# A change to a kernel

A Trainium2 kernel in Tile. Each change is traced through the code before it is run; then its result is given, and at the end why.

## The inputs

From the reference program:

~~~python
D_MODEL = 1024
BATCH = 1
SEQ = 1024
DEPTH = 2
GRID_W = 64
CTX_LEN = 256
HEAD_DIM = 64
D_CONV = 512
CONV_K = 31
NA_HEADS = 8
NA_MAX_ROWS = 8
NA_COLS = 16
WA_HEADS = 8
WA_KV_HEADS = 2
WA_WINDOW = 128
WA_BLOCK = 128
ROPE_BASE = 10000.0
EPS = 1e-6
D_NA = NA_HEADS * HEAD_DIM
D_WA = WA_HEADS * HEAD_DIM
D_WA_KV = WA_KV_HEADS * HEAD_DIM
SPLIT_SIZES = (2 * D_CONV, D_CONV, D_NA, D_NA, D_NA, D_NA, D_WA, D_WA_KV, D_WA_KV, D_WA, 3 * D_MODEL)
D_IN = sum(SPLIT_SIZES)
SPLIT_POINTS = tuple(int(v) for v in np.cumsum(SPLIT_SIZES)[:-1])
SPLIT_STARTS = (0,) + SPLIT_POINTS
kernel_name = 'hybrid_conv_natten_swa_prefix_dit_block'
_drawn_inputs = setup_inputs
def setup_inputs(seed: int = 0) -> dict:
    key = jax.random.key(seed)
    ks = jax.random.split(key, 24)
    L = DEPTH
    def nrm(k, shape, s):
        return jax.random.normal(k, shape, jnp.float32) * s
    return {
        'x': nrm(ks[0], (BATCH, SEQ, D_MODEL), 1.0),
        'c': nrm(ks[1], (BATCH, D_MODEL), 1.0),
        'ctx': nrm(ks[2], (BATCH, CTX_LEN, D_MODEL), 1.0),
        'c_ctx': nrm(ks[3], (D_MODEL,), 1.0),
        'norm_g': 1.0 + nrm(ks[4], (L, D_MODEL), 0.02),
        'w_ada': nrm(ks[5], (L, D_MODEL, 3 * D_MODEL), 0.5 * D_MODEL ** -0.5),
        'b_ada': nrm(ks[6], (L, 3 * D_MODEL), 0.02),
        'w_in': nrm(ks[7], (L, D_MODEL, D_IN), D_MODEL ** -0.5),
        'conv_w': nrm(ks[8], (L, CONV_K, D_CONV), CONV_K ** -0.5),
        'conv_b': nrm(ks[9], (L, D_CONV), 0.02),
        'cln_g': 1.0 + nrm(ks[10], (L, D_CONV), 0.02),
        'cln_b': nrm(ks[11], (L, D_CONV), 0.02),
        'w_proj_a': nrm(ks[12], (L, D_CONV, D_MODEL), D_CONV ** -0.5),
        'na_q_norm': 1.0 + nrm(ks[13], (L, HEAD_DIM), 0.02),
        'na_k_norm': 1.0 + nrm(ks[14], (L, HEAD_DIM), 0.02),
        'na_rpb': nrm(ks[15], (L, NA_HEADS, 2 * NA_MAX_ROWS - 1, 2 * NA_COLS - 1), 0.1),
        'w_proj_b': nrm(ks[16], (L, D_NA, D_MODEL), D_NA ** -0.5),
        'wa_q_norm': 1.0 + nrm(ks[17], (L, HEAD_DIM), 0.02),
        'wa_k_norm': 1.0 + nrm(ks[18], (L, HEAD_DIM), 0.02),
        'wa_sink': nrm(ks[19], (L, WA_HEADS), 1.0),
        'w_proj_c': nrm(ks[20], (L, D_WA, D_MODEL), D_WA ** -0.5),
        'w_o': nrm(ks[21], (L, D_MODEL, D_MODEL), D_MODEL ** -0.5),
    }
def setup_inputs(seed=0):
    import zlib
    import numpy as np
    out = dict(_drawn_inputs(seed))
    spreads = {}
    factors = {'ctx': 4.247,
     'norm_g': 8.0,
     'b_ada': 5.991,
     'conv_b': 8.0,
     'cln_g': 8.0,
     'cln_b': 8.0,
     'na_q_norm': 8.0,
     'na_k_norm': 8.0,
     'na_rpb': 8.0,
     'wa_q_norm': 8.0,
     'wa_k_norm': 8.0,
     'wa_sink': 8.0}
    for name, (base, spread) in spreads.items():
        noise = np.random.default_rng([zlib.crc32(name.encode()), seed]).standard_normal(out[name].shape)
        drawn = base * np.exp(spread * noise) if base else spread * noise
        out[name] = jnp.asarray(drawn.astype(out[name].dtype))
    for name, factor in factors.items():
        out[name] = (out[name] * factor).astype(out[name].dtype)
    return out
~~~

## The kernel

This version passes the check below. Parts that the changes do not touch are left out, as marked.

~~~python
from contextlib import ExitStack
import numpy as np
import concourse.bass as bass
import concourse.tile as tile
from concourse import mybir
from concourse._compat import with_exitstack
F32 = mybir.dt.float32
F32R = mybir.dt.float32r
I32 = mybir.dt.int32
AF = mybir.ActivationFunctionType
ALU = mybir.AluOpType
AX = mybir.AxisListType
PSUM = bass.MemoryType.PSUM
DRAM = bass.MemoryType.DRAM
L = 2
D = 1024
S = 1024
NC = 256
T = S + NC
EPS = 1e-6
NEG = -3.0e38
FILL_NS = 2150.0
KC = 8
UW = 384
UC = 320
TAPS = 31
CPAD = 15
COL0 = (0, 8, 24, 32)
GROUPS = ((0, 512), (512, 512), (1024, 256))
# ... lines 30 to 39 left out
):
# ... lines 41 to 43 left out
    const = ctx.enter_context(tc.tile_pool(name="const", bufs=1))
    hpool = ctx.enter_context(tc.tile_pool(name="hpool", bufs=1))
    ps_mm = ctx.enter_context(tc.tile_pool(name="ps_mm", bufs=2, space=PSUM))
    ps_s = ctx.enter_context(tc.tile_pool(name="ps_s", bufs=1, space=PSUM))
    ps_t = ctx.enter_context(tc.tile_pool(name="ps_t", bufs=1, space=PSUM))
    ps_pv = ctx.enter_context(tc.tile_pool(name="ps_pv", bufs=1, space=PSUM))
    ps_tr = ctx.enter_context(tc.tile_pool(name="ps_tr", bufs=1, space=PSUM))
    dram = ctx.enter_context(tc.tile_pool(name="dram", bufs=1, space=DRAM))
    ident = const.tile([128, 128], F32, name="ident")
    nc.sync.dma_start(out=ident, in_=ident_in)
    ones = const.tile([128, 128], F32, name="ones")
    nc.vector.memset(ones, 1.0)
    mask_t = const.tile([128, 896], F32, name="mask_t")
    nc.sync.dma_start(out=mask_t, in_=wa_mask)
    c_t = const.tile([128, KC, 2], F32, name="c_t")
    nc.sync.dma_start(out=c_t, in_=cc)
    sc_t = const.tile([128, KC, 2], F32, name="sc_t")
    nc.scalar.activation(sc_t, c_t, AF.Tanh, scale=0.5)
    nc.vector.tensor_scalar(sc_t, sc_t, 0.5, 0.5, ALU.mult, ALU.add)
    nc.vector.tensor_tensor(sc_t, sc_t, c_t, ALU.mult)
    x1_d = dram.tile([KC, 128, T], F32, name="x1_d")
    glu_d = dram.tile([4, 128, T], F32, name="glu_d")
    cv_d = dram.tile([4, 128, T], F32, name="cv_d")
    act_d = {br: dram.tile([4, 128, T], F32, name=f"act_{br}_d") for br in "abc"}
    v_d = [[dram.tile([T, 256 if u < 4 else 128], F32, name=f"v_d{l}{u}") for u in range(6)] for l in range(L)]
    qk_d = [[dram.tile([T, 256 if u < 4 else UC], F32, name=f"qk_d{l}{u}") for u in range(6)] for l in range(L)]
    def dump(name, ap):
        if dbg is not None and name in dbg:
            nc.sync.dma_start(out=dbg[name], in_=ap)
    def rsqrt(pool, v, y, tagp):
        shape = list(v.shape)
        a = pool.tile(shape, F32, tag=tagp + "_a", name=tagp + "_a")
        nc.vector.tensor_scalar(a.bitcast(I32), v.bitcast(I32), 1, None, ALU.logical_shift_right)
        nc.vector.tensor_scalar(y.bitcast(I32), a.bitcast(I32), -1, 0x5F3759DF - (1 << 31), ALU.mult, ALU.add)
        for _ in range(3):
            nc.vector.tensor_tensor(a, y, y, ALU.mult)
            nc.vector.scalar_tensor_tensor(a, a, 0.5, v, ALU.mult, ALU.mult)
            nc.vector.scalar_tensor_tensor(y, a, 1.5, y, ALU.subtract, ALU.mult)
    mods = []
    for l in range(L):
        m = const.tile([128, 24, 2], F32, name=f"mod{l}")
        mods.append(m)
# ... lines 86 to 92 stand in the diff
        ld("conv_w", conv_w[l], [128, 4, TAPS])
        ld("conv_b", conv_b[l], [128, 4])
# ... lines 95 to 101 stand in the diff
        n = nj * 128
        ps = ps_tr.tile([128, 512], F32, tag="tr", name="ada_ps")
        src = w_ada[l].rearrange("(k p) n -> p k n", p=128)
        for k0 in range(0, KC, 4):
            w = pool.tile([128, 4, n], F32, tag=tag, bufs=bufs, name="w_ada_t")
            nc.sync.dma_start(out=w, in_=src[:, k0:k0 + 4, j0 * 128:j0 * 128 + n])
            for k in range(4):
                nc.tensor.matmul(
                    ps[0:2, 0:n], lhsT=sc_t[:, k0 + k, :], rhs=w[:, k, :], start=(k0 + k == 0), stop=(k0 + k == KC - 1)
# ... lines 111 to 116 stand in the diff
        nc.vector.tensor_tensor(
            mods[l][:, j0:j0 + nj, :],
            pt[:, 0:2 * nj].rearrange("p (j c) -> p j c", c=2),
            lc["b_ada"][:, j0:j0 + nj, None].to_broadcast([128, nj, 2]),
            ALU.add,
        )
    def gain_cols(l, lc):
        g = const.tile([128, KC, 2], F32, tag="gcol", name=f"gcol{l}")
        nc.vector.scalar_tensor_tensor(
            g, mods[l][:, 8:16, :], 1.0, lc["norm_g"][:, :, None].to_broadcast([128, KC, 2]), ALU.add, ALU.mult
        )
        return g
    def split_tiles(gi):
        n = GROUPS[gi][1]
# ... lines 131 to 133 left out
    def build_h(l, gi, xt, g, pool):
        n = GROUPS[gi][1]
        ci = 1 if gi == 2 else 0
        ps = ps_tr.tile([128, 512], F32, tag="tr", name="ss_ps")
        for k in range(KC):
            sq = pool.tile([128, n], F32, tag="t", bufs=3, name="sq")
            nc.scalar.activation(sq, xt[:, k, :], AF.Square)
            nc.tensor.matmul(ps[:, 0:n], lhsT=ones, rhs=sq, start=(k == 0), stop=(k == KC - 1))
        v = pool.tile([128, n], F32, tag="t", bufs=3, name="var")
        nc.vector.tensor_scalar(v, ps[:, 0:n], 1.0 / D, EPS, ALU.mult, ALU.add)
        r = pool.tile([128, n], F32, tag="t", bufs=3, name="rstd")
        rsqrt(pool, v, r, "t")
        hh, hl = split_tiles(gi)
        for k in range(KC):
            nc.vector.tensor_tensor(xt[:, k, :], xt[:, k, :], r, ALU.mult)
            nc.gpsimd.tensor_scalar(
                xt[:, k, :], xt[:, k, :], g[:, k, ci:ci + 1], mods[l][:, k, ci:ci + 1], ALU.mult, ALU.add
            )
            nc.scalar.activation(hh[:, k, :], xt[:, k, :], AF.Copy)
            nc.vector.tensor_tensor(hl[:, k, :], xt[:, k, :], f32(hh[:, k, :]), ALU.subtract)
        return hh, hl
    def unit_weights(l, u, pa):
        ws = []
        for k in range(KC):
            raw = pa.tile([128, UW], F32, tag="ru", bufs=3, name="ru")
            nc.sync.dma_start(out=raw, in_=wU[l, u, :, k, :])
            w = pa.tile([128, 2, UW], F32R, tag="wu", bufs=8, name="wu")
            nc.scalar.activation(w[:, 0, :], raw, AF.Copy)
# ... lines 162 to 167 stand in the diff
        nqk = 64 * nh
        ws = unit_weights(l, u, pa)
        ss = st["pool"].tile([128, 10, 5], F32, tag="ss", bufs=3, name="ss")
        rstd = st["pool"].tile([128, 10, 5], F32, tag="rstd", bufs=4, name="rstd")
        if l > 0:
            nc.vector.memset(ss[:, 8:10, :], 1.0)
        for t in range(10):
# ... lines 175 to 177 left out
            ps = ps_mm.tile([128, 512], F32, tag="mm", name="u_ps")
            c0 = 0 if full else (128 if na else 256)
            for k in range(KC):
                for i, (a, b) in enumerate(((hh, 0), (hh, 1), (hl, 0))):
                    nc.tensor.matmul(
                        ps[:, c0:UW], lhsT=a[:, k, off * 128:(off + 1) * 128], rhs=ws[k][:, b, c0:UW],
                        start=(k == 0 and i == 0), stop=(k == KC - 1 and i == 2),
                    )
                if k < KC - 1:
                    yield 3 * max((UW - c0) / 2.4, 107)
            h0 = c0 // 64
            sq = pa.tile([128, UC], F32, tag="sq", bufs=1, name="usq")
            nc.scalar.activation(sq[:, c0:nqk], ps[:, c0:nqk], AF.Square)
            nc.vector.tensor_reduce(
                ss[:, t, h0:nh], sq[:, c0:nqk].rearrange("p (h d) -> p h d", d=64), AX.X, ALU.add
# ... lines 193 to 198 stand in the diff
            pv = ps[:, nqk:UW].rearrange("p (a d) -> p a d", d=64)
            nc.scalar.activation(vt[:, 0:nv, 0, :], pv, AF.Copy)
            nc.vector.tensor_tensor(vt[:, 0:nv, 1, :], pv, f32(vt[:, 0:nv, 0, :]), ALU.subtract)
            nc.sync.dma_start(
                out=v_d[l][u][t * 128:(t + 1) * 128, :],
                in_=f32(vt[:, 0:nv]).rearrange("p a b d -> p (a b d)"),
            )
            yield 3 * max((UW - c0) / 2.4, 107)
        var = st["pool"].tile([128, 10, 5], F32, tag="var", bufs=1, name="var")
        nc.vector.tensor_scalar(var[:, :, 0:nh], ss[:, :, 0:nh], 1.0 / 64, EPS, ALU.mult, ALU.add)
        rsqrt(st["pool"], var[:, :, 0:nh], rstd[:, :, 0:nh], "nwt")
        st[u] = rstd
    def transposed(src, col, gi):
        t0, nt = ((0, 4), (4, 4), (8, 2))[gi]
        ps = ps_tr.tile([128, 512], F32, tag="tr", name="t_ps")
        for j in range(nt):
            nc.tensor.transpose(ps[:, j * 128:(j + 1) * 128], src[:, t0 + j, col:col + 128], ident)
        return ps
    def build_q(l, src, col, half, na, pb, res):
        qt = pb.tile([128, T], F32R, tag="qst", bufs=2, name="qst")
        res.append(qt)
        for gi in range(3 if l == 0 else 2):
            o, n = GROUPS[gi]
            ps = transposed(src, col, gi)[64 * half:64 * half + 64, 0:n]
            hi, lo = qt[0:64, o:o + n], qt[64:128, o:o + n]
            if na and gi < 2:
                ps = ps.rearrange("p (r b c) -> p r b c", r=8, b=4)
                hi = hi.rearrange("p (b r c) -> p r b c", b=4, r=8)
                lo = lo.rearrange("p (b r c) -> p r b c", b=4, r=8)
            nc.scalar.activation(hi, ps, AF.Copy)
            nc.vector.tensor_tensor(lo, ps, f32(hi), ALU.subtract)
            yield
    def build_k(src, col, scale, pb, res):
        kh = pb.tile([128, T], F32R, tag="kh", bufs=2, name="kh")
        kl = pb.tile([128, T], F32R, tag="kl", bufs=2, name="kl")
        res.append((kh, kl))
        for gi in range(3):
            o, n = GROUPS[gi]
            ps = transposed(src, col, gi)
# ... lines 238 to 245 left out
    def na_build(l, head, st, lc, pb, hs):
        u, hd = head // 2, head % 2
        rstd = st[u]
        nqt = 10 if l == 0 else 8
        src = qk_d[l][u].rearrange("(t p) c -> p t c", p=128)
        ld = pb.tile([128, 10, 128], F32, tag="ld", bufs=1, name="ld")
        nc.sync.dma_start(out=ld[:, 0:nqt, 0:64], in_=src[:, 0:nqt, hd * 64:hd * 64 + 64])
        nc.sync.dma_start(out=ld[:, :, 64:128], in_=src[:, :, 128 + hd * 64:128 + hd * 64 + 64])
        nm = pb.tile([128, 10, 192], F32, tag="nm", bufs=1, name="nrm")
        nc.gpsimd.tensor_tensor(
            nm[:, 0:nqt, 0:64], ld[:, 0:nqt, 0:64], rstd[:, 0:nqt, hd:hd + 1].to_broadcast([128, nqt, 64]), ALU.mult
        )
        if nqt < 10:
            nc.gpsimd.memset(nm[:, nqt:10, 0:64], 0.0)
        nc.gpsimd.tensor_tensor(
            nm[:, :, 64:128], ld[:, :, 64:128], rstd[:, :, 2 + hd:3 + hd].to_broadcast([128, 10, 64]), ALU.mult
        )
        nc.gpsimd.tensor_scalar(nm[:, :, 128:192], nm[:, :, 64:128], 1.0, 1.0, ALU.mult, ALU.mult)
        vc = pb.tile([128, 2, 128], F32R, tag="vc", bufs=2, name="vc")
        vsrc = v_d[l][u][:, hd * 128:hd * 128 + 128]
        nc.sync.dma_start(out=f32(vc), in_=vsrc[S:T, :].rearrange("(t p) c -> p t c", p=128))
        yield
        res = []
        yield from build_k(nm, 64, lc["kg"], pb, res)
        yield from build_q(l, nm, 0, 0, True, pb, res)
        hs.update(kk=res[0], qt=res[1], vc=vc, vsrc=vsrc)
    def na_tiles(l, head, lc, pb, hs, bias_t):
        u, hd = head // 2, head % 2
        kk, qt, vc, vsrc = hs["kk"], hs["qt"], hs["vc"], hs["vsrc"]
        dst = act_d["b"][u][64 * hd:64 * hd + 64]
        for b in range(4):
            vp = pb.tile([128, 4, 128], F32R, tag="vp", bufs=2, name="vp")
            v4 = vsrc[0:S, :].rearrange("(r c) e -> r c e", c=64)
            for rg in range(4):
                nc.sync.dma_start(out=f32(vp[:, rg, :]), in_=v4[rg * 4:rg * 4 + 4, COL0[b]:COL0[b] + 32, :])
            pair = [None, dst[:, 0:S].rearrange("p (g x) -> p g x", g=2)[:, :, b * 128:(b + 1) * 128]]
            for g in range(2):
                def win(kt, g=g, b=b):
                    return kt[:, 0:S].rearrange("p (r c) -> p r c", c=64)[:, 4 * g:4 * g + 12, COL0[b]:COL0[b] + 32]
                vl = [vp[:, g + c, :] for c in range(3)] + [vc[:, c, :] for c in range(2)]
                bt = bias_t[g]
                nc.sync.dma_start(out=bt[:, 0:384], in_=na_bias[l, head, g * 4 + b])
                nc.gpsimd.tensor_scalar(bt[:, 0:384], bt[:, 0:384], -1.0, 1.0, ALU.mult, ALU.mult)
                yield Tile(qt, g * 512 + b * 128, kk, win, 384, bt, None, vl, pair, g, pb)
        if l == 0:
            pair = [None, dst[:, S:T].rearrange("p (g x) -> p g x", g=2)]
# ... lines 292 to 315 stand in the diff
        rstd = st[u]
        nqt = 10 if l == 0 else 8
        src = qk_d[l][u].rearrange("(t p) c -> p t c", p=128)
        if j == 0:
            ld = pb.tile([128, 10, 128], F32, tag="ld", bufs=1, name="ld")
            nc.sync.dma_start(out=ld[:, :, 0:64], in_=src[:, :, 256:320])
# ... lines 322 to 328 stand in the diff
            yield from build_k(nm, 0, -0.125, pb, res)
            st["kk"] = res[0]
            wv = pb.tile([128, 10, 128], F32R, tag="wv", bufs=1, name="wv")
            nc.sync.dma_start(out=f32(wv), in_=v_d[l][u].rearrange("(t p) c -> p t c", p=128))
            st["wv"] = wv
        if j % 2 == 0:
            ld = pb.tile([128, 10, 128], F32, tag="ld", bufs=1, name="ld")
            nc.sync.dma_start(out=ld[:, 0:nqt, :], in_=src[:, 0:nqt, j * 64:j * 64 + 128])
            nm = pb.tile([128, 10, 192], F32, tag="nm", bufs=1, name="nrm")
            v = nm[:, :, 0:128].rearrange("p t (h d) -> p t h d", d=64)
            lv = ld.rearrange("p t (h d) -> p t h d", d=64)
            for i in range(2):
                nc.gpsimd.tensor_tensor(
# ... lines 342 to 348 stand in the diff
        yield from build_q(l, st["nm"], 0, j % 2, False, pb, res)
        hs.update(kk=st["kk"], wv=st["wv"], qt=res[0])
    def wa_tiles(l, head, lc, pb, hs):
        kk, wv, qt = hs["kk"], hs["wv"], hs["qt"]
        dst = act_d["c"][head // 2][64 * (head % 2):64 * (head % 2) + 64]
        sink = lc["sink"][:, head:head + 1]
        for n2 in range(5 if l == 0 else 4):
            pair = [None, dst[:, n2 * 256:(n2 + 1) * 256].rearrange("p (g x) -> p g x", g=2)]
            for i in range(2):
# ... lines 358 to 371 left out
                yield Tile(
                    qt, n * 128, kk, win, w, bias, sink, [wv[:, c, :] for c in chunks], pair, i, pb, ctx_first=(n == 7)
                )
    class Tile:
        def __init__(self, qt, q0, kk, win, w, bias, sink, vlist, pair, idx, pb, ctx_first=False):
            self.qt, self.q0, self.kk, self.win, self.w, self.bias, self.sink = qt, q0, kk, win, w, bias, sink
# ... lines 378 to 380 left out
        def scores(self):
# ... lines 382 to 385 left out
            cx = 512 if not self.ctx_first else 0
            wo = 512 - w if not self.ctx_first else 256
            if w:
                for i, kt in enumerate(self.kk):
                    nc.tensor.matmul(sp[:, wo:wo + w], lhsT=q, rhs=self.win(kt), start=(i == 0), stop=(i == 1))
            for i, kt in enumerate(self.kk):
                nc.tensor.matmul(sp[:, cx:cx + 256], lhsT=q, rhs=kt[:, S:T], start=(i == 0), stop=(i == 1))
# ... lines 393 to 399 stand in the diff
                scalar=-NEG if self.sink is None else self.sink, op0=ALU.add, op1=ALU.min, accum_out=nm,
            )
            if self.sink is not None:
                n += 1
            self.den = pb.tile([128, 1], F32, tag="den", bufs=4, name="den")
            nc.scalar.activation(
                self.p[:, 0:n], self.p[:, 0:n], AF.Exp, bias=nm, scale=-1.0, accum_out=self.den
# ... lines 407 to 412 left out
        def turn(self):
# ... lines 414 to 420 left out
            nc.vector.tensor_tensor(self.pt[:, 0:nch, 1, :], tv, f32(self.pt[:, 0:nch, 0, :]), ALU.subtract)
        def values(self):
            if self.idx == 0:
                self.pair[0] = new_pv()
            pv = self.pair[0][:, self.idx].rearrange("p b c -> p (b c)")
            for c in range(self.nch):
                nc.tensor.matmul(
                    pv, lhsT=self.vlist[c], rhs=self.pt[:, c].rearrange("p i q -> p (i q)"),
# ... lines 429 to 432 left out
    def combine(pv, dst, pb):
        a = pb.tile([128, 2, 128], F32, tag="cb_a", bufs=1, name="cb_a")
        nc.scalar.activation(a, pv[:, :, 1, :], AF.Copy)
        b = pb.tile([128, 2, 128], F32, tag="cb_b", bufs=1, name="cb_b")
        nc.vector.tensor_tensor(b, pv[:, :, 0, :], a, ALU.add)
# ... lines 438 to 443 left out
        t = ps_pv.tile([128, 512], F32, tag="pv", name="pv")
# ... lines 445 to 447 left out
        raw = pw.tile([128, 4, 128], F32, tag="rf", bufs=3, name="rf")
        nc.sync.dma_start(out=raw[:, 0:n, :], in_=src)
        w = pw.tile([128, 4, 2, 128], F32R, tag="wf", bufs=4, name="wf")
# ... lines 451 to 455 left out
    def run(gen):
        for _ in gen:
            pass
    class Fill:
# ... lines 460 to 462 left out
        def add(self, name, gen):
            self.items.append((name, gen))
        def pull(self, ns):
            self.debt += ns
            while self.debt > 0 and self.items:
                self.step()
            if not self.items:
                self.debt = 0.0
# ... lines 471 to 475 left out
        def finish(self, name):
            while any(n == name for n, _ in self.items):
                self.step()
            self.debt = 0.0
    def product(w, hx, n, ps):
        hh, hl = hx
        kn = 4 * len(w)
        for k in range(kn):
            wt = w[k // 4]
            for i, (b, a) in enumerate(((0, hh), (0, hl), (1, hh))):
                nc.tensor.matmul(
                    ps[:, 0:n], lhsT=wt[:, k % 4, b, :], rhs=a[:, k, 0:n],
                    start=(k == 0 and i == 0), stop=(k == kn - 1 and i == 2),
                )
            if k < kn - 1:
                yield 3 * max(n / 2.4, 107)
# ... lines 492 to 499 left out
    def glu(l, c, h, pw, ngr):
        wv_ = load_block(wF[l, c], pw)
        wg_ = load_block(wF[l, 4 + c], pw)
        for gi in range(ngr):
            o, n = GROUPS[gi]
            pg = mm_tile("glu_g")
            yield from product(wg_, h[gi], n, pg)
            pvv = mm_tile("glu_v")
            yield from product(wv_, h[gi], n, pvv)
            t = pw.tile([128, 512], F32, tag="t", bufs=3, name="glu_t")
            nc.scalar.activation(t[:, 0:n], pg[:, 0:n], AF.Tanh, scale=0.5)
            nc.vector.scalar_tensor_tensor(t[:, 0:n], t[:, 0:n], 1.0, pvv[:, 0:n], ALU.add, ALU.mult)
# ... lines 512 to 571 stand in the diff
        half = 0.25 if br == "a" else 0.5
        og = []
        for gi in range(ngr):
            n = GROUPS[gi][1]
            og.append((
                py.tile([128, 4, n], F32R, tag=f"ogh{gi}", name=f"ogh{gi}"),
                py.tile([128, 4, n], F32R, tag=f"ogl{gi}", name=f"ogl{gi}"),
            ))
        for c in range(4):
            w = load_block(wF[l, i0 + c], pw)
            for gi in range(ngr):
                o, n = GROUPS[gi]
                ov = px.tile([128, 544], F32, tag="cv", bufs=2, name="ov")
                nc.sync.dma_start(out=ov[:, 0:n], in_=act_d[br][c][:, o:o + n])
                ps = mm_tile("gt_ps")
                run(product(w, h[gi], n, ps))
                t = pw.tile([128, 512], F32, tag="t", bufs=3, name="gt_t")
                nc.scalar.activation(t[:, 0:n], ps[:, 0:n], AF.Tanh, scale=0.5)
                nc.vector.scalar_tensor_tensor(t[:, 0:n], t[:, 0:n], 1.0, ps[:, 0:n], ALU.add, ALU.mult)
                a0, a1 = t[:, 0:n], ov[:, 0:n]
                if br == "b" and gi < 2:
                    a0 = a0.rearrange("p (r b c) -> p r b c", r=8, b=4)
                    a1 = a1.rearrange("p (b r c) -> p r b c", b=4, r=8)
                nc.gpsimd.tensor_tensor(a0, a0, a1, ALU.mult)
                nc.scalar.activation(og[gi][0][:, c, :], t[:, 0:n], AF.Copy, scale=half)
# ... lines 597 to 602 stand in the diff
            for gi in range(ngr):
                n = GROUPS[gi][1]
                pg = mm_tile("mg_ps")
                run(product(wg, h[gi], n, pg))
                pp = s_tile("pp_ps")
                run(product(wp, og[gi], n, pp))
                t = pw.tile([128, 512], F32, tag="t", bufs=3, name="mg_t")
                nc.scalar.activation(t[:, 0:n], pg[:, 0:n], AF.Tanh, scale=0.5)
                if first:
                    nc.vector.scalar_tensor_tensor(y[gi][:, f, :], t[:, 0:n], 1.0, pp[:, 0:n], ALU.add, ALU.mult)
# ... lines 613 to 618 stand in the diff
            for gi in gis:
                o, n = GROUPS[gi]
                ci = 1 if gi == 2 else 0
                xr = px.tile([128, 544], F32, tag="cv", bufs=2, name="xr")
                nc.sync.dma_start(out=xr[:, 0:n], in_=xsrc[f][:, o:o + n])
                ps = mm_tile("wo_ps")
                run(product(w, ysp[gi], n, ps))
                nc.vector.scalar_tensor_tensor(
                    y[gi][:, f, :], ps[:, 0:n], mods[l][:, 16 + f, ci:ci + 1], xr[:, 0:n], ALU.mult, ALU.add
                )
                dst = out if l == L - 1 else x1_d
                nc.sync.dma_start(out=dst[f][:, o:o + n], in_=y[gi][:, f, :])
    def sched():
        return tc.manual_schedule(engines={mybir.EngineType.PE})
    def attention(l, st, lc, pb, fill):
# ... lines 634 to 641 stand in the diff
            if i in need:
                fill.finish(f"u{need[i]}")
            if i < 8:
                return na_build(l, i, st, lc, pb, info[i])
            return wa_build(l, i - 8, st, lc, pb, info[i])
        run(build(0))
        last = []
        for i in range(16):
            nxt = None
# ... lines 651 to 668 stand in the diff
        last[-1].turn()
        last[-2].values()
        last[-1].values()
    lc = load_layer_consts(0)
    pa = None
    h = {}
    def k_gain(lc):
        nc.vector.tensor_scalar(lc["sink"], lc["sink"], -1.0, None, ALU.mult)
        lc["kg"] = const.tile([128, 1], F32, tag="lc_kg", name="kg")
# ... lines 678 to 680 left out
    for l in range(L):
        ngr = 3 if l == 0 else 2
        with ExitStack() as sw:
            pools = {}
            def left(nm):
                return tc.tile_pool(name=f"{nm}{l}", bufs=1, reuse_waits="tile", side="left")
            def right(nm):
                return tc.tile_pool(name=f"{nm}{l}", bufs=1, reuse_waits="tile", side="right")
            spa = ExitStack()
            pa = spa.enter_context(left("pa"))
            if l == 0:
                with right("st") as st:
                    xs = {}
                    for gi in range(3):
                        o, n = GROUPS[gi]
# ... lines 696 to 702 stand in the diff
                        h[gi] = build_h(0, gi, xs[gi], g, st)
            def glu_all():
                spa.close()
                pools["pw"] = sw.enter_context(left("pw"))
# ... lines 707 to 713 stand in the diff
                    fill.add(f"u{u}", project_unit(l, u, h, lc, pa, state))
                fill.add("glu", glu_all())
                attention(l, state, lc, pb, fill)
                fill.finish("glu")
            pw = pools["pw"]
            px = sw.enter_context(left("px"))
# ... lines 720 to 738 stand in the diff
                ysp[gi] = split_tiles(gi)
                for k in range(KC):
                    nc.scalar.activation(ysp[gi][0][:, k, :], y[gi][:, k, :], AF.Copy, scale=0.5)
                    nc.vector.scalar_tensor_tensor(
                        ysp[gi][1][:, k, :], y[gi][:, k, :], 0.5, f32(ysp[gi][0][:, k, :]), ALU.mult, ALU.subtract
                    )
            xsrc = xT if l == 0 else x1_d
            output_pass(l, (0,), y, ysp, pw, px, lc, xsrc)
            if l + 1 < L:
                lc = lc_next
                g = gain_cols(l + 1, lc)
                k_gain(lc)
                h[0] = build_h(l + 1, 0, y[0], g, pw)
            output_pass(l, (1, 2)[:ngr - 1], y, ysp, pw, px, lc, xsrc)
            if l + 1 < L:
                for gi in (1, 2):
                    h[gi] = build_h(l + 1, gi, y[gi], g, pw)
        if stop == f"l{l}":
            return
_ORDER = [
    "xT", "cc", "w_ada", "b_ada", "norm_g", "wU", "wF", "wP", "wO", "conv_w", "conv_b", "cln_g", "cln_b",
    "na_gain", "wa_gain", "na_bias", "wa_sink", "wa_mask", "rope", "ident_in",
]
def _layout(inp):
    f = np.float32
    a = {k: np.asarray(v) for k, v in inp.items()}
    r = {}
    xt = np.concatenate([a["x"][0], a["ctx"][0]], axis=0).T
    r["xT"] = xt.reshape(KC, 128, T)
    r["cc"] = np.stack([a["c"][0].reshape(KC, 128).T, a["c_ctx"].reshape(KC, 128).T], axis=-1)
    r["w_ada"] = a["w_ada"]
    cols = lambda v, n: v.reshape(L, n, 128).transpose(0, 2, 1)
# ... lines 771 to 774 left out
    for u in range(4):
        us.append(np.concatenate([w[:, :, b + u * 128:b + (u + 1) * 128] for b in (1536, 2048, 2560)], axis=-1))
    for g in range(2):
        us.append(np.concatenate([
            w[:, :, 3584 + g * 256:3584 + (g + 1) * 256], w[:, :, 4096 + g * 64:4096 + (g + 1) * 64],
            w[:, :, 4224 + g * 64:4224 + (g + 1) * 64]], axis=-1))
    r["wU"] = np.stack(us, axis=1).reshape(L, 6, KC, 128, UW).transpose(0, 1, 3, 2, 4)
    starts = [0, 512, 1024, 3072, 4352] + [4864 + 512 * i for i in range(6)]
    blocks = np.concatenate([w[:, :, s:s + 512] for s in starts], axis=-1)
    r["wF"] = blocks.reshape(L, KC, 128, 44, 128).transpose(0, 3, 2, 1, 4)
    r["wP"] = np.stack([a["w_proj_a"], a["w_proj_b"], a["w_proj_c"]], axis=1).reshape(
        L, 3, 4, 128, KC, 128).transpose(0, 1, 4, 3, 2, 5)
    r["wO"] = a["w_o"].reshape(L, KC, 128, KC, 128).transpose(0, 3, 2, 1, 4)
    r["conv_w"] = a["conv_w"].reshape(L, TAPS, 4, 128).transpose(0, 3, 2, 1)
    for n in ("conv_b", "cln_g", "cln_b"):
# ... lines 790 to 796 stand in the diff
    r["wa_mask"] = np.zeros((128, 896), f)
    r["wa_mask"][:, 256:640] = np.where(np.abs(s[None, :] - 128 - q[:, None]) <= 128, 0.0, -NEG)
    padded = np.concatenate([a["na_rpb"].reshape(L, 8, 15 * 31), np.full((L, 8, 1), NEG, f)], axis=-1)
    idx = np.full((8, 128, 384), 15 * 31, np.int64)
    for g in range(2):
        for b in range(4):
            i = 8 * g + q // 16
# ... lines 804 to 806 left out
            rs = np.clip(i - 4, 0, 8)[:, None]
            cs = np.clip(j - 8, 0, 48)[:, None]
            ok = (kr >= rs) & (kr < rs + 8) & (kc >= cs) & (kc < cs + 16)
            at = (kr[None] - i[:, None] + 7) * 31 + kc[None] - j[:, None] + 15
            idx[g * 4 + b] = np.where(ok, at, 15 * 31)
    r["na_bias"] = padded[:, :, idx]
    inv = (f(10000.0) ** (-np.arange(16, dtype=f) / f(16))).astype(f)
    pos = np.concatenate([
        2 * np.arange(8)[:, None] + np.arange(128)[None, :] // 64, np.arange(128)[None, :] % 64]).astype(f)
    ang = pos[:, :, None] * inv
    r["rope"] = np.stack([np.cos(ang), np.sin(ang)], axis=2).astype(f).transpose(1, 0, 2, 3)
    r["ident_in"] = np.eye(128, dtype=f)
    return {k: np.ascontiguousarray(v) for k, v in r.items()}
def kernel(**inputs):
    import concourse.bacc as bacc
    from concourse.bass_utils import run_bass_kernel_spmd
    arrays = _layout(inputs)
    nc = bacc.Bacc("TRN2", target_bir_lowering=False, num_devices=1)
    args = [
        nc.dram_tensor("in_" + n, arrays[n].shape, mybir.dt.from_np(arrays[n].dtype), kind="ExternalInput").ap()
        for n in _ORDER
    ]
    args.append(nc.dram_tensor("out_y", (KC, 128, S), F32, kind="ExternalOutput").ap())
# ... lines 830 to 832 left out
    y = np.asarray(res.results[0]["out_y"]).reshape(D, S)
    return np.ascontiguousarray(y.T)[None]
~~~

## The check

Each version is built for the chip and then run in the instruction-level simulator with its race detector on. The run must end, and the outputs must be finite and agree with the reference within bounds. A version can fail by a data race, a semaphore race, a deadlock, NaN or inf, wrong values, a read of memory that it has not written, or a refusal by the build. The simulator fills memory that was never written with NaN and refuses most reads of bytes that still belong to an earlier tile. Tile gives a tile its slot at its first write; tiles of one tag take their slots in the order in which the code first writes them, while other ready work may be reordered; a deadlock over slots is found when the kernel is built.

## Change 1, to the kernel above

~~~diff
--- before.py
+++ after.py
@@ -86,7 +86,7 @@
     def load_layer_consts(l):
         t = {}
         def ld(nm, src, shape):
-            t[nm] = const.tile(shape, F32, tag="lc_" + nm, name=f"lc_{nm}{l}")
+            t[nm] = const.tile(shape, F32, tag="lc_" + nm, bufs=2, name=f"lc_{nm}{l}")
             nc.sync.dma_start(out=t[nm], in_=src)
         ld("b_ada", b_ada[l], [128, 24])
         ld("norm_g", norm_g[l], [128, KC])
@@ -95,7 +95,6 @@
         ld("cln_g", cln_g[l], [128, 4])
         ld("cln_b", cln_b[l], [128, 4])
         ld("na_gain", na_gain[l], [128, 2])
-        ld("wa_gain", wa_gain[l], [128, 2, 64])
         ld("sink", wa_sink[l], [128, 8])
         return t
     def ada_block(l, lc, pool, j0, nj, tag, bufs):
@@ -111,6 +110,7 @@
                 )
         row = pool.tile([2, n], F32, tag="ada_r", bufs=1, name="ada_row")
         nc.vector.tensor_copy(row, ps[0:2, 0:n])
+        yield
         pt = ps_tr.tile([128, 512], F32, tag="tr", name="ada_pt")
         for j in range(nj):
             nc.tensor.transpose(pt[:, 2 * j:2 * j + 2], row[:, j * 128:(j + 1) * 128], ident[0:2, 0:2])
@@ -162,6 +162,23 @@
             nc.vector.tensor_tensor(w[:, 1, :], raw, f32(w[:, 0, :]), ALU.subtract)
             ws.append(w)
         return ws
+    def wa_rope(v, t, gain, pool, tab):
+        nh = v.shape[1]
+        nc.gpsimd.tensor_tensor(v, v, gain, ALU.mult)
+        if t >= 8:
+            return
+        r1 = pool.tile([128, 160], F32, tag="r1", bufs=1, name="r1")
+        r2 = pool.tile([128, 160], F32, tag="r2", bufs=1, name="r2")
+        vv = v.rearrange("p h (e i f) -> p h e i f", e=2, i=2)
+        a1 = r1.rearrange("p (h i f) -> p h i f", i=2, f=16)
+        a2 = r2.rearrange("p (h i f) -> p h i f", i=2, f=16)
+        bc = [128, nh, 2, 16]
+        for e in range(2):
+            cs, sn = tab[:, 8 if e else t, 0, :], tab[:, 8 if e else t, 1, :]
+            nc.gpsimd.tensor_tensor(a1, vv[:, :, e], cs[:, None, None, :].to_broadcast(bc), ALU.mult)
+            nc.gpsimd.tensor_tensor(a2, vv[:, :, e], sn[:, None, None, :].to_broadcast(bc), ALU.mult)
+            nc.gpsimd.tensor_tensor(vv[:, :, e, 0], a1[:, :, 0], a2[:, :, 1], ALU.subtract)
+            nc.gpsimd.tensor_tensor(vv[:, :, e, 1], a1[:, :, 1], a2[:, :, 0], ALU.add)
     def project_unit(l, u, h, lc, pa, st):
         na = u < 4
         nh = 4 if na else 5
@@ -193,6 +210,9 @@
             )
             stg = pa.tile([128, UC], F32, tag="stg", bufs=2, name="stg")
             nc.scalar.activation(stg[:, c0:nqk], ps[:, c0:nqk], AF.Copy)
+            if not na:
+                h1 = c0 // 64
+                wa_rope(stg[:, c0:nqk].rearrange("p (h d) -> p h d", d=64), t, lc["wa_gain"][:, h1:5, :], pa, st["rope"])
             nc.sync.dma_start(out=qk_d[l][u][t * 128:(t + 1) * 128, c0:nqk], in_=stg[:, c0:nqk])
             vt = pa.tile([128, 2, 2, 64], F32R, tag="vr", bufs=2, name="vr")
             nv = 2 if na else 1
@@ -292,24 +312,6 @@
             for j in range(2):
                 vl = [vc[:, c, :] for c in range(2)]
                 yield Tile(qt, S + j * 128, kk, None, 0, mask_t, None, vl, pair, j, pb)
-    def wa_rope(v, t0, t1, nh, lcg, pb, st_rope):
-        for t in range(t0, t1):
-            vt = v[:, t]
-            nc.gpsimd.tensor_tensor(vt, vt, lcg[:, None, :].to_broadcast([128, nh, 64]), ALU.mult)
-            if t >= 8:
-                continue
-            r1 = pb.tile([128, 128], F32, tag="r1", bufs=1, name="r1")
-            r2 = pb.tile([128, 128], F32, tag="r2", bufs=1, name="r2")
-            vv = vt.rearrange("p h (e i f) -> p h e i f", e=2, i=2)
-            a1 = r1[:, 0:64 * nh].rearrange("p (h e i f) -> p h e i f", e=2, i=2, f=16)
-            a2 = r2[:, 0:64 * nh].rearrange("p (h e i f) -> p h e i f", e=2, i=2, f=16)
-            for e in range(2):
-                cs, sn = st_rope[:, 8 if e else t, 0, :], st_rope[:, 8 if e else t, 1, :]
-                bc = [128, nh, 2, 16]
-                nc.gpsimd.tensor_tensor(a1[:, :, e], vv[:, :, e], cs[:, None, None, :].to_broadcast(bc), ALU.mult)
-                nc.gpsimd.tensor_tensor(a2[:, :, e], vv[:, :, e], sn[:, None, None, :].to_broadcast(bc), ALU.mult)
-            nc.gpsimd.tensor_tensor(vv[:, :, :, 0], a1[:, :, :, 0], a2[:, :, :, 1], ALU.subtract)
-            nc.gpsimd.tensor_tensor(vv[:, :, :, 1], a1[:, :, :, 1], a2[:, :, :, 0], ALU.add)
     def wa_build(l, head, st, lc, pb, hs):
         g, j = head // 4, head % 4
         u = 4 + g
@@ -322,7 +324,6 @@
             nm = pb.tile([128, 10, 192], F32, tag="nm", bufs=1, name="nrm")
             kv = nm[:, :, 0:64]
             nc.gpsimd.tensor_tensor(kv, ld[:, :, 0:64], rstd[:, :, 4:5].to_broadcast([128, 10, 64]), ALU.mult)
-            wa_rope(kv[:, :, None, :], 0, 10, 1, lc["wa_gain"][:, 1, :], pb, st["rope"])
             nc.gpsimd.tensor_scalar(nm[:, :, 64:128], kv, 1.0, 1.0, ALU.mult, ALU.mult)
             yield
             res = []
@@ -342,7 +343,6 @@
                     v[:, 0:nqt, i, :], lv[:, 0:nqt, i, :],
                     rstd[:, 0:nqt, j + i:j + i + 1].to_broadcast([128, nqt, 64]), ALU.mult
                 )
-            wa_rope(v, 0, nqt, 2, lc["wa_gain"][:, 0, :], pb, st["rope"])
             st["nm"] = nm
             yield
         res = []
@@ -393,7 +393,7 @@
             n = w + 256
             self.p = pb.tile([128, 641], F32, tag="p", bufs=3, name="p")
             if self.sink is not None:
-                nc.gpsimd.tensor_scalar(self.p[:, n:n + 1], self.sink, 1.0, 1.0, ALU.mult, ALU.mult)
+                nc.vector.tensor_copy(self.p[:, n:n + 1], self.sink)
             nm = pb.tile([128, 1], F32, tag="nmx", bufs=4, name="nmx")
             nc.vector.tensor_tensor_reduce(
                 out=self.p[:, 0:n], in0=sp[:, o:o + n], in1=self.bias[:, 0:n], scale=1.0,
@@ -512,60 +512,65 @@
             nc.gpsimd.tensor_scalar(t[:, 0:n], t[:, 0:n], 0.5, 1.0, ALU.mult, ALU.mult)
             nc.sync.dma_start(out=glu_d[c][:, o:o + n], in_=t[:, 0:n])
             yield 6 * max(n / 2.4, 107)
-    def conv(l, c, lc, pw, px, ngr):
-        for gi in range(ngr):
-            o, n = GROUPS[gi]
-            lo, hi = (0, S) if gi < 2 else (S, T)
-            a = px.tile([128, 544], F32, tag="cva", bufs=1, name="cv_in")
-            s0, s1 = max(o - CPAD, lo), min(o + n + CPAD, hi)
-            d0 = s0 - (o - CPAD)
-            if d0:
-                nc.gpsimd.memset(a[:, 0:d0], 0.0)
-            if d0 + s1 - s0 < n + 2 * CPAD:
-                nc.gpsimd.memset(a[:, d0 + s1 - s0:n + 2 * CPAD], 0.0)
-            nc.sync.dma_start(out=a[:, d0:d0 + s1 - s0], in_=glu_d[c][:, s0:s1])
-            r = px.tile([128, 544], F32, tag="cvr", bufs=1, name="cv_out")
-            nc.vector.tensor_scalar(
-                r[:, 0:n], a[:, 0:n], lc["conv_w"][:, c, 0:1], lc["conv_b"][:, c:c + 1], ALU.mult, ALU.add
+    def conv(l, gi, c, lc, px):
+        o, n = GROUPS[gi]
+        lo, hi = (0, S) if gi < 2 else (S, T)
+        a = px.tile([128, 544], F32, tag="cva", bufs=1, name="cv_in")
+        s0, s1 = max(o - CPAD, lo), min(o + n + CPAD, hi)
+        d0 = s0 - (o - CPAD)
+        if d0:
+            nc.gpsimd.memset(a[:, 0:d0], 0.0)
+        if d0 + s1 - s0 < n + 2 * CPAD:
+            nc.gpsimd.memset(a[:, d0 + s1 - s0:n + 2 * CPAD], 0.0)
+        nc.sync.dma_start(out=a[:, d0:d0 + s1 - s0], in_=glu_d[c][:, s0:s1])
+        r = px.tile([128, 544], F32, tag="cvr", bufs=1, name="cv_out")
+        nc.vector.tensor_scalar(
+            r[:, 0:n], a[:, 0:n], lc["conv_w"][:, c, 0:1], lc["conv_b"][:, c:c + 1], ALU.mult, ALU.add
+        )
+        for k in range(1, TAPS):
+            nc.vector.scalar_tensor_tensor(
+                r[:, 0:n], a[:, k:k + n], lc["conv_w"][:, c, k:k + 1], r[:, 0:n], ALU.mult, ALU.add
             )
-            for k in range(1, TAPS):
-                nc.vector.scalar_tensor_tensor(
-                    r[:, 0:n], a[:, k:k + n], lc["conv_w"][:, c, k:k + 1], r[:, 0:n], ALU.mult, ALU.add
-                )
-            nc.sync.dma_start(out=cv_d[c][:, o:o + n], in_=r[:, 0:n])
-    def conv_norm(l, lc, pw, px, ngr):
-        for gi in range(ngr):
-            o, n = GROUPS[gi]
-            xs = []
-            ps = ps_tr.tile([128, 512], F32, tag="tr", name="ln_ps")
-            for c in range(4):
-                tg = ("cv", "cv", "cva", "cvr")[c]
-                a = px.tile([128, 544], F32, tag=tg, bufs=2 if c < 2 else 1, name="ln_in")
-                nc.sync.dma_start(out=a[:, 0:n], in_=cv_d[c][:, o:o + n])
-                nc.tensor.matmul(ps[:, 0:n], lhsT=ones, rhs=a[:, 0:n], start=(c == 0), stop=(c == 3))
-                xs.append(a)
-            ps2 = ps_pv.tile([128, 512], F32, tag="pv", name="ln_ps2")
-            for c in range(4):
-                a = xs[c]
-                nc.vector.scalar_tensor_tensor(a[:, 0:n], ps[:, 0:n], -1.0 / 512, a[:, 0:n], ALU.mult, ALU.add)
-                sq = pw.tile([128, 512], F32, tag="t", bufs=3, name="ln_sq")
-                nc.scalar.activation(sq[:, 0:n], a[:, 0:n], AF.Square)
-                nc.tensor.matmul(ps2[:, 0:n], lhsT=ones, rhs=sq[:, 0:n], start=(c == 0), stop=(c == 3))
-            v = pw.tile([128, 512], F32, tag="t", bufs=3, name="ln_v")
-            nc.vector.tensor_scalar(v[:, 0:n], ps2[:, 0:n], 1.0 / 512, EPS, ALU.mult, ALU.add)
-            r = pw.tile([128, 512], F32, tag="t", bufs=3, name="ln_r")
-            rsqrt(px, v[:, 0:n], r[:, 0:n], "t")
-            for c in range(4):
-                a = xs[c]
-                nc.gpsimd.tensor_tensor(a[:, 0:n], a[:, 0:n], r[:, 0:n], ALU.mult)
-                nc.gpsimd.tensor_scalar(
-                    a[:, 0:n], a[:, 0:n], lc["cln_g"][:, c:c + 1], lc["cln_b"][:, c:c + 1], ALU.mult, ALU.add
-                )
-                t = pw.tile([128, 512], F32, tag="t", bufs=3, name="ln_t")
-                nc.scalar.activation(t[:, 0:n], a[:, 0:n], AF.Tanh, scale=0.5)
-                nc.vector.scalar_tensor_tensor(a[:, 0:n], t[:, 0:n], 1.0, a[:, 0:n], ALU.add, ALU.mult)
-                nc.sync.dma_start(out=act_d["a"][c][:, o:o + n], in_=a[:, 0:n])
-    def branch(l, br, h, pw, px, py, y, first, ngr):
+            if k % 8 == 0:
+                yield
+        nc.sync.dma_start(out=cv_d[c][:, o:o + n], in_=r[:, 0:n])
+    def conv_norm(l, gi, lc, pw, px):
+        o, n = GROUPS[gi]
+        xs = []
+        ps = ps_tr.tile([128, 512], F32, tag="tr", name="ln_ps")
+        for c in range(4):
+            tg = ("cv", "cv", "cva", "cvr")[c]
+            a = px.tile([128, 544], F32, tag=tg, bufs=2 if c < 2 else 1, name="ln_in")
+            nc.sync.dma_start(out=a[:, 0:n], in_=cv_d[c][:, o:o + n])
+            xs.append(a)
+        yield
+        for c in range(4):
+            nc.tensor.matmul(ps[:, 0:n], lhsT=ones, rhs=xs[c][:, 0:n], start=(c == 0), stop=(c == 3))
+        yield
+        ps2 = ps_pv.tile([128, 512], F32, tag="pv", name="ln_ps2")
+        sqs = []
+        for c in range(4):
+            a = xs[c]
+            nc.vector.scalar_tensor_tensor(a[:, 0:n], ps[:, 0:n], -1.0 / 512, a[:, 0:n], ALU.mult, ALU.add)
+            sq = pw.tile([128, 512], F32, tag="t", bufs=3, name="ln_sq")
+            nc.scalar.activation(sq[:, 0:n], a[:, 0:n], AF.Square)
+            nc.tensor.matmul(ps2[:, 0:n], lhsT=ones, rhs=sq[:, 0:n], start=(c == 0), stop=(c == 3))
+            yield
+        v = pw.tile([128, 512], F32, tag="t", bufs=3, name="ln_v")
+        nc.vector.tensor_scalar(v[:, 0:n], ps2[:, 0:n], 1.0 / 512, EPS, ALU.mult, ALU.add)
+        r = pw.tile([128, 512], F32, tag="t", bufs=3, name="ln_r")
+        rsqrt(px, v[:, 0:n], r[:, 0:n], "t")
+        for c in range(4):
+            a = xs[c]
+            nc.gpsimd.tensor_tensor(a[:, 0:n], a[:, 0:n], r[:, 0:n], ALU.mult)
+            nc.gpsimd.tensor_scalar(
+                a[:, 0:n], a[:, 0:n], lc["cln_g"][:, c:c + 1], lc["cln_b"][:, c:c + 1], ALU.mult, ALU.add
+            )
+            t = px.tile([128, 512], F32, tag="t_a", bufs=1, name="ln_t")
+            nc.scalar.activation(t[:, 0:n], a[:, 0:n], AF.Tanh, scale=0.5)
+            nc.vector.scalar_tensor_tensor(a[:, 0:n], t[:, 0:n], 1.0, a[:, 0:n], ALU.add, ALU.mult)
+            nc.sync.dma_start(out=act_d["a"][c][:, o:o + n], in_=a[:, 0:n])
+    def branch(l, br, h, pw, px, py, y, first, ngr, side):
         i0 = {"a": 8, "b": 12, "c": 16}[br]
         j0 = {"a": 20, "b": 28, "c": 36}[br]
         pi = "abc".index(br)
@@ -597,6 +602,7 @@
                 nc.vector.scalar_tensor_tensor(
                     og[gi][1][:, c, :], t[:, 0:n], half, f32(og[gi][0][:, c, :]), ALU.mult, ALU.subtract
                 )
+                next(side, None)
         for f in range(KC):
             wg = load_block(wF[l, j0 + f], pw)
             wp = [load_w(wP[l, pi, f], pw)]
@@ -613,6 +619,7 @@
                 else:
                     nc.vector.scalar_tensor_tensor(t[:, 0:n], t[:, 0:n], 1.0, pp[:, 0:n], ALU.add, ALU.mult)
                     nc.gpsimd.tensor_tensor(y[gi][:, f, :], y[gi][:, f, :], t[:, 0:n], ALU.add)
+                next(side, None)
     def output_pass(l, gis, y, ysp, pw, px, lc, xsrc):
         for f in range(KC):
             w = load_block(wO[l, f], pw)
@@ -634,8 +641,6 @@
         need = {0: 0, 2: 1, 4: 2, 6: 3, 8: 4, 12: 5}
         info = [{} for _ in range(16)]
         bias_t = [pb.tile([128, 640], F32, name=f"bias{i}") for i in range(2)]
-        st["rope"] = pb.tile([128, 9, 2, 16], F32, name="rope_t")
-        nc.sync.dma_start(out=st["rope"], in_=rope)
         for bt in bias_t:
             nc.gpsimd.memset(bt[:, 384:640], 0.0)
         def build(i):
@@ -651,18 +656,19 @@
             tiles = na_tiles(l, i, lc, pb, info[i], bias_t) if i < 8 else wa_tiles(l, i - 8, lc, pb, info[i])
             for n, tile_ in enumerate(tiles):
                 tile_.scores()
+                f = FILL_NS * (0.6 if tile_.w == 0 else 1.0)
+                fill.pull(f * 0.5)
                 if len(last) > 1:
                     last[-2].values()
-                f = FILL_NS * (0.6 if tile_.w == 0 else 1.0)
-                fill.pull(f * 0.4)
                 if last:
                     last[-1].turn()
                 tile_.weights()
-                if n == 1 and i < 15:
+                if n == 0 and i < 15:
                     nxt = build(i + 1)
-                if nxt is not None and n > 0:
+                    next(nxt)
+                if nxt is not None and n > 1:
                     next(nxt, None)
-                fill.pull(f * 0.6)
+                fill.pull(f * 0.5)
                 last = last[-1:] + [tile_]
             if nxt is not None:
                 run(nxt)
@@ -696,7 +702,7 @@
                         xs[gi] = st.tile([128, KC, n], F32, name=f"x{gi}")
                         nc.sync.dma_start(out=xs[gi], in_=xT[:, :, o:o + n].rearrange("k p t -> p k t"))
                     for j in range(0, 16, 2):
-                        ada_block(0, lc, st, j, 2, "ada", 5)
+                        run(ada_block(0, lc, st, j, 2, "ada", 5))
                     g = gain_cols(0, lc)
                     k_gain(lc)
                     for gi in range(3):
@@ -707,7 +713,10 @@
                 for c in range(4):
                     yield from glu(l, c, h, pools["pw"], ngr)
             with right("pb") as pb, sched():
-                state = {"pool": pb}
+                state = {"pool": pb, "rope": pb.tile([128, 9, 2, 16], F32, name="rope_t")}
+                nc.sync.dma_start(out=state["rope"], in_=rope)
+                lc["wa_gain"] = pb.tile([128, 5, 64], F32, name="wa_gain_t")
+                nc.sync.dma_start(out=lc["wa_gain"], in_=wa_gain[l])
                 fill = Fill()
                 run(project_unit(l, 0, h, lc, pa, state))
                 for u in range(1, 6):
@@ -720,19 +729,27 @@
             py = sw.enter_context(right("py"))
             sw.enter_context(sched())
             y = {gi: py.tile([128, KC, GROUPS[gi][1]], F32, name=f"y{gi}") for gi in range(ngr)}
-            branch(l, "b", h, pw, px, py, y, True, ngr)
-            branch(l, "c", h, pw, px, py, y, False, ngr)
-            for c in range(4):
-                conv(l, c, lc, pw, px, ngr)
-            conv_norm(l, lc, pw, px, ngr)
-            for j in range(16, 24):
-                ada_block(l, lc, pw, j, 1, "rf", 3)
-            branch(l, "a", h, pw, px, py, y, False, ngr)
-            lc_next = None
-            if l + 1 < L:
-                lc_next = load_layer_consts(l + 1)
-                for j in range(16):
-                    ada_block(l + 1, lc_next, pw, j, 1, "rf", 3)
+            def side_work():
+                for gi in range(ngr):
+                    for c in range(4):
+                        yield from conv(l, gi, c, lc, px)
+                for gi in range(ngr):
+                    yield from conv_norm(l, gi, lc, pw, px)
+            def side_ada():
+                for j in range(16, 24):
+                    yield from ada_block(l, lc, pw, j, 1, "rf", 3)
+                    yield
+                if l + 1 < L:
+                    for j in range(16):
+                        yield from ada_block(l + 1, lc_next, pw, j, 1, "rf", 3)
+                        yield
+            lc_next = load_layer_consts(l + 1) if l + 1 < L else None
+            side, ada = side_work(), side_ada()
+            branch(l, "b", h, pw, px, py, y, True, ngr, side)
+            branch(l, "c", h, pw, px, py, y, False, ngr, side)
+            run(side)
+            branch(l, "a", h, pw, px, py, y, False, ngr, ada)
+            run(ada)
             ysp = {}
             for gi in range(ngr):
                 n = GROUPS[gi][1]
@@ -790,7 +807,7 @@
         r[n] = cols(a[n], 4)
     r["na_gain"] = np.stack([np.concatenate([a[n]] * 2, axis=-1) for n in ("na_q_norm", "na_k_norm")], axis=-1)
     r["wa_gain"] = np.broadcast_to(
-        np.stack([a["wa_q_norm"], a["wa_k_norm"]], axis=1)[:, None], (L, 128, 2, 64))
+        np.stack([a["wa_q_norm"]] * 4 + [a["wa_k_norm"]], axis=1)[:, None], (L, 128, 5, 64))
     r["wa_sink"] = np.broadcast_to(a["wa_sink"][:, None, :], (L, 128, 8))
     q = np.arange(128)
     s = np.arange(384)
~~~

### Trace

1. The hunks in order.
- `ld`: every `lc_` tag gets `bufs=2`; `wa_gain` leaves `load_layer_consts`.
- `ada_block`: a `yield` after the copy into `row`; tags "tr", "ada_r".
- New `wa_rope` on GpSimd, tags "r1", "r2" of [128,160] in `pa`; called in `project_unit` on `stg`.
- The old `wa_rope` and its two calls in `wa_build` are removed.
- The sink column of `p` moves from GpSimd to VectorE.
- `conv`, `conv_norm` become generators per group; `ln_t` moves to px tag "t_a".
- `branch` calls `next(side, None)` after each (c, gi) and each (f, gi); tags "cv", "t", "rf".
- `attention`: the pulls move; `build(i + 1)` starts at n == 0.
- `rope_t` and `wa_gain_t` [128,5,64] are loaded into `pb` before `project_unit`.
- Main loop: `side_work` runs inside branches b and c, `side_ada` inside a.
- Host: `wa_gain` becomes (L,128,5,64).

2. Do the rope shapes hold? For a full tile c0 = 0, nqk = 320: `v` is [128,5,64], `gain` [128,5,64], `a1` = 160/32 = 5 heads, `bc` = [128,5,2,16]. For c0 = 256, `v` is [128,1,64] and `gain` is `[:, 4:5, :]`. `full` is set in lines left out; the `memset(ss[:, 8:10, :])` for l > 0 points to t = 8, 9, where `if t >= 8: return` comes before `a1` is used. All operands are SBUF, legal for GpSimd.

3. Is the value the same? Before: raw · rstd · gain, then rotation. Now: raw · gain, rotation, then rstd in `wa_build`. rstd is one scalar per token and head, and rotation is linear, so the order commutes. `ss` is formed from `ps`, not from the rotated `stg`. For each e, `a1` and `a2` are both computed from `vv[:, :, e]` before either half is overwritten. Heads 0 to 3 take `wa_q_norm` and head 4 `wa_k_norm`, matching the 256 + 64 columns of `wU`. `state["rope"]` and `lc["wa_gain"]` are each written by a DMA ahead of the first `project_unit`.

4. `lc_next` is now loaded while `conv_w`, `cln_g` of layer 0 are still to be read. With `bufs=2` layer 1 takes the second slot of each tag, so no load waits on a layer-0 release.

5. Space. `pa` gains 2 × 640 B; `pb` gains 1280 B and loses 2 × 512 B; `const` grows by about 0.7 KiB. "t_a" is already the tag that `rsqrt(px, ..., "t")` forms. Pool sizes stand partly in lines left out, so the total cannot be formed.

6. `attention`: `na_build(i + 1)` at n == 0 writes the next `vc` (`bufs=2`), whose slot belonged to head i−1. At n = 0, `last[-2].values()` covers the second-last tile of head i−1; its last tile reads `vc` at n = 1. The `vc` write is a DMA, and no PE instruction before n = 1's `values()` needs it, since `next(nxt, None)` resumes at n > 1. `kh`, `kl`, `qst` are first written at n ≥ 2, after all scores of head i−1. Six steps remain over n = 2..7 or `run(nxt)`.

7. Count the side steps. Layer 0, ngr = 3. `conv` yields at k = 8, 16, 24: 3 yields × 12 calls = 36 yields. Each branch calls `next` 4·3 + 8·3 = 36 times. Branch b therefore consumes yields 1 to 36. Call 37, after (c=0, gi=0) of branch c, finishes the last `conv` and runs `conv_norm(gi=0)` up to its first `yield`.

8. What holds tag "cv" at call 37? `tg = ("cv", "cv", "cva", "cvr")[c]` with `bufs=2`: `xs[0]` and `xs[1]` are written by DMA and take both "cv" slots of px. They are read last at the end of `conv_norm`, by `nc.sync.dma_start(out=act_d["a"][c]..., in_=a[:, 0:n])`.

9. Control returns to branch c's gate loop, (c=0, gi=1): `ov = px.tile([128, 544], F32, tag="cv", bufs=2, name="ov")`. In tag order this `ov` follows `xs[0]` and `xs[1]`, so its DMA waits until one of them is released, that is until the tail of `conv_norm(0)`, traced at call 43.

10. Can that tail run before this `ov` is used? Tag "t" in pw has 3 slots. Written in order:
- T1 = `gt_t` (0,1); call 38 issues only matmuls.
- T2 = `gt_t` (0,2); call 39 gives T3 = `ln_sq` c=0.
- T4 = `gt_t` (1,0); call 40 gives T5 = `ln_sq` c=1.
- T6 = `gt_t` (1,1); call 41 gives T7; then T8, T9; later `ln_v`, `ln_r`.

Each `gt_t` is released only after `nc.gpsimd.tensor_tensor(a0, a0, a1, ALU.mult)`, which reads its `ov`. T1 and T2 hold two slots with no `ov`. T3 takes the third, and its matmul frees it. T4 takes that slot and also waits for an `ov`. All three slots are now held by T1, T2, T4.

11. T5 = `ln_sq` for c=1 finds no slot. Without it `ps2` never completes, `ln_v` and `ln_r` are never written, and `xs[0]`, `xs[1]` are never released. The `ov` of (0,1) needs exactly that release. The cycle is: `ov` needs "cv", "cv" needs `ln_r`, `ln_r` needs T5, T5 needs a "t" slot, and the "t" slots need `ov`. Could T5 be written ahead of T4? Tiles of one tag are first written in code order, so it cannot. The earlier `ov` of (0,0) precedes `xs[0]` in tag order and frees the slot that `xs[1]` takes; it adds no third slot.

12. The pinned PE order gives a second loop. `mm_tile("gt_ps")` for (1,1) needs a PSUM slot whose Tanh needs T6, and the `ln_ps2` matmuls for c = 2, 3 stand behind such products. The body of `mm_tile` is left out, so this adds nothing to the finding.

13. Layer 1, ngr = 2: 24 yields and 24 calls in branch b, so `conv_norm` again starts inside branch c's gate loop, with the same cycle.

14. Remaining places. `ada_block` across its `yield`: `ps` is released by the copy to `row`, and `pt` follows in "tr"; branch a prints no use of "tr" or "ada_r". The "rf" tiles `w` are read by matmuls traced before the `yield`. `mods[l][:, 16:24]` is finished by `run(ada)` before `output_pass`. `ln_t` on "t_a" follows the `rsqrt` scratch, whose last read precedes the first write of `ln_t`. The sink copy is [128,1] SBUF to SBUF on VectorE, at column n, outside the reduce's output `p[:, 0:n]`.

15. Weighing. The rope move, the constants and the attention order close. The slot cycle of steps 8 to 11 follows from printed tags and counts and holds on every schedule. A space refusal is possible but not supported by any sum that can be formed. The forecast is a deadlock over the "cv" and "t" slots, found when the kernel is built.

Verdict before the run: it deadlocks (chance of passing: 4 in 100).

### Result

The version deadlocked.

~~~text
DeadlockException: Deadlock detected!
Tile ov_11808 (needed by I-11809, InstDMACopy from kernel.py::590) is waiting for a slot of tag 'cv' of pool 'px0' (bufs=2); all of that tag's slots are held by ln_in_11800, ln_in_11802.
Tile ln_in_12091 (needed by I-12092, InstDMACopy from kernel.py::544) is waiting for a slot of tag 'cva' of pool 'px0' (bufs=1); all of that tag's slots are held by ln_in_11804.
Tile ln_in_12093 (needed by I-12094, InstDMACopy from kernel.py::544) is waiting for a slot of tag 'cvr' of pool 'px0' (bufs=1); all of that tag's slots are held by ln_in_11806.
Tile wf_12172 (needed by I-12173, InstActivation from kernel.py::451) is waiting for a slot of tag 'wf' (without tag= or offset=, a tile's tag is its name) of pool 'pw0' (bufs=4); all of that tag's slots are held by wf_11885, wf_11890, wf_12006, wf_12011.
Tile rf_12296 (needed by I-12297, InstDMACopy from kernel.py::449) is waiting for a slot of tag 'rf' (without tag= or offset=, a tile's tag is its name) of pool 'pw0' (bufs=3); all of that tag's slots are held by rf_12170, rf_12175, rf_12291.
Tile ln_sq_11927 (needed by I-11928, InstActivation from kernel.py::556) is waiting for a slot of tag 't' of pool 'pw0' (bufs=3); all of that tag's slots are held by gt_t_11835, gt_t_11872, gt_t_11920.
If the tiles on a line above must be live at the same time, raise bufs= for their tag or give some of them another tag.
  line 847, in kernel: with tile.TileContext(nc) as tc:
~~~

## Trying a fix

Steps 8 to 11 found it: ln_in_11800 and ln_in_11802 hold both "cv" slots of px0 across yields, ov_11808 waits, and ln_sq_11927 waits behind three gt_t tiles. `ov` needs a tag whose tiles all end within one step; "t" of pw is one.

~~~diff
--- before.py
+++ after.py
@@ -587,5 +587,5 @@
             for gi in range(ngr):
                 o, n = GROUPS[gi]
-                ov = px.tile([128, 544], F32, tag="cv", bufs=2, name="ov")
+                ov = pw.tile([128, 512], F32, tag="t", bufs=3, name="ov")
                 nc.sync.dma_start(out=ov[:, 0:n], in_=act_d[br][c][:, o:o + n])
                 ps = mm_tile("gt_ps")
~~~

Only `ln_in` and the later `xr` remain on "cv". Every "t" tile ends before the next `yield` or `next(side, None)`, the yields of `product` that `run` drains aside, with at most two live at once: `ov` with `gt_t`, `ln_v` with `ln_r`, or `var` with `rstd`. Three slots suffice and no pool grows. The risks are a bank conflict in the left-out `mm_tile` or `s_tile`, the early `vc` write in layer 1, a space refusal from the change itself, and a value fault that the deadlock hid. Chance of passing: 82 in 100.

The patched version passed the check.

The pass confirms that moving `ov` off "cv" breaks the wait, with `conv_norm` still interleaved in branch c. It cures the fault. `ov` now shares three "t" slots with `gt_t`. Holding `conv_norm` back until branch c's gate loop ends was another place to mend. Space totals rest on left-out lines; the patched version was not run on a chip.

## Why change 1 failed

The deciding rule is Tile's slot rule, stated by the message: a tile waits while all slots of its tag are held. In straight code such as this kernel's, it is enough that every new tile finds a free slot of its tag when only releases earlier in the code are counted. A release later in the code also serves, as for the `vc` write of step 6, if nothing that leads to it waits for the new tile. Here the release of `ln_in` came later and did wait for `ov`. The original kernel had no such wait on "cv" because `conv_norm` ran whole between branches c and a, so no `ov` was written while its tiles held "cv".

On a chip. The build stops while the instructions are being ordered, so no program exists and nothing reaches a chip.

The trace in hindsight. Steps 7 to 11 decided it.

Step 5 is false in "`const` grows by about 0.7 KiB": the second slots add 712 B, but the 512 B `wa_gain` tile leaves, a net 200 B before padding.

Step 2 guessed where `full` is false, and step 6 assumed the yields of `build_k`; both are left out. Step 6 also follows `na_build` alone. In `wa_build` with odd `j` no `yield` precedes `build_q`, so `qst` is first written at n = 0, not n ≥ 2, though still after all scores of head i−1. In layer 1 `build_q` yields twice, not three times.

Step 12 is false: T6 is written by the Tanh of the (1,1) product itself, and the PSUM tiles before that product are read into T1, T2 and T4, so it waits on no slot that needs T6. In the pinned PE order it stands behind the `ln_ps2` matmul for c = 1, and the message lists no PSUM wait.

Step 13 was not tested alone, since the message names only slot waits in `px0` and `pw0`. The patched version keeps that interleaving in both layers and passes. It also keeps the rope move, the attention order and the pool sizes, which settles those doubts for the check.

To carry over. When a generator is interleaved into another loop through `next`, count its yields against the calls to find where each phase lands. Then check whether tiles it holds across a `yield` take every slot of a tag that the host loop needs before the generator reaches their release.
